# Two-layer transformer: forget-gate attention, latent attention, and convolution-gated feed-forward blocks

A Trainium2 kernel in Tile, and a series of changes to it. Each change is traced through the code, then its result is given.

The kernel keeps the residual `xT` in SBUF and runs four blocks in turn under the pools `fx`, `ffn0`, `ml` and `ffn1`; `cp`, `wp` and `bp` stay open throughout. Weight matrices come in on the sync queue through `load_w`, which splits each into a high and a low F32R part, and TensorE sums three products into PSUM tiles of the tags `acc` and `att`. ScalarE and VectorE evacuate, normalise, take the softmax and split again, while GpSimd takes squares, part of the rotation and the constant loads. Tile derives the waits for tile accesses from those accesses: tiles of one tag share its slots, and a tile's release depends on all its accessors. Tile pads each tile to a multiple of 32 B per partition, and the SBUF pools share 212,832 B per partition, which is the 208 KiB that the Trainium skill's page "SBUF — State Buffer" leaves after the DMA scratch, less 160 B held back by the build.

## The inputs

The reference program's inputs, by name, type and shape:

~~~text
x: float32 [1, 512, 1024]
fox_norm: float32 [1, 1024]
w_fox_in: float32 [1, 1024, 3088]
b_fox_f: float32 [1, 16]
w_fox_out: float32 [1, 1024, 1024]
kv_in_norm: float32 [1024]
w_dkv: float32 [1024, 320]
kv_norm: float32 [256]
w_uk: float32 [256, 2048]
w_uv: float32 [256, 2048]
mla_norm: float32 [1, 1024]
w_dq: float32 [1, 1024, 768]
q_norm: float32 [1, 768]
w_uq: float32 [1, 768, 3072]
w_mla_out: float32 [1, 2048, 1024]
ffn_norm: float32 [2, 1024]
w_ffn_in: float32 [2, 1024, 5632]
ffn_conv_w: float32 [2, 3, 5632]
ffn_conv_b: float32 [2, 5632]
w_ffn_out: float32 [2, 2816, 1024]
final_norm: float32 [1024]
~~~

## The kernel

This version passes the check below.

~~~python
from contextlib import ExitStack
import concourse.bass as bass
import concourse.tile as tile
from concourse import mybir
from concourse._compat import with_exitstack
F32 = mybir.dt.float32
F32R = mybir.dt.float32r
AF = mybir.ActivationFunctionType
ALU = mybir.AluOpType
AX = mybir.AxisListType
PSUM = bass.MemoryType.PSUM
DRAM = bass.MemoryType.DRAM
P = 128
S = 512
NT = S // P
D = 1024
KD = D // P
DEPTH = 2
FH, FD = 16, 64
MH, MN, MR, MV = 16, 128, 64, 128
KVL, QL = 256, 768
KQ = QL // P
KL = KVL // P
DFF = 2816
KF = DFF // P
EPS = 1e-6
NEG = -1e38
BIG = 3e38
FSCALE = FD ** -0.5
MSCALE = (MN + MR) ** -0.5
G_FOX, G_FFN, G_KVIN, G_MLA, G_KV, G_Q, G_FIN, G_N = 0, 8, 24, 32, 40, 42, 48, 56
C_ID, C_MF, C_MM, C_COS, C_SIN, C_U, C_N = 0, 128, 640, 1152, 1664, 2176, 2688
R2 = 4
VCH = (0, 384, 768, 1040)
FOX_FILL = {12: (4, (0,) * 4), 13: ((0, 0, 1, 1), (1,) * 4), 14: ((0, 1, 2, 2), (2,) * 4), 15: ((2,), (3,) * 7)}
MLA_FILL = {13: ((), ((0, 6),)), 14: (((0, 6),), ((0, 2), (1, 1))), 15: (((0, 1), (1, 2)), ((1, 5),))}
FIN_POOL = (6, 7)
ROPE_POOL = (0,)
@with_exitstack
def tile_kernel(ctx, tc, xT_d, gains_d, bf_d, const_d, conv_d, wv_d, wq_d, wk_d, wfo_d,
                wdq_d, wdkv_d, wuqn_d, wuqr_d, wuk_d, wuv_d, wmo_d, wfi_d, wfu_d, out_d):
    nc = tc.nc
    v, a, g, pe = nc.vector, nc.scalar, nc.gpsimd, nc.tensor
    cp = ctx.enter_context(tc.tile_pool(name="cp", bufs=1))
    wp = ctx.enter_context(tc.tile_pool(name="wp", bufs=2))
    bp = ctx.enter_context(tc.tile_pool(name="bp", bufs=3))
    ps = ctx.enter_context(tc.tile_pool(name="ps", bufs=3, space=PSUM))
    dp = ctx.enter_context(tc.tile_pool(name="dp", bufs=1, space=DRAM))
    cnt = [0]
    def T(pool, shape, dt, tag, bufs=None):
        cnt[0] += 1
        kw = {} if bufs is None else {"bufs": bufs}
        return pool.tile(shape, dt, tag=tag, name=f"{tag}_{cnt[0]}", **kw)
    def acc():
        return T(ps, [P, 512], F32, "acc", 3)
    def att():
        return T(ps, [P, 512], F32, "att", 5)
    def r2():
        return T(cp, [P, 512], F32, "r2", R2)
    def big(k, name):
        return T(bp, [P, 8, 2, S], F32R, "big", 3)[:, :k]
    def f(ap):
        return ap.bitcast(F32)
    def mm3(out, w, x, start, stop):
        (wh, wl), (xh, xl) = w, x
        pe.matmul(out, wh, xh, start=start, stop=False)
        pe.matmul(out, wh, xl, start=False, stop=False)
        pe.matmul(out, wl, xh, start=False, stop=stop)
    def load_w(src, shape, gain=None, eng=None, into=None, pieces=1):
        n = 1
        for s in shape[1:]:
            n *= s
        raw = T(wp, [P, 1024], F32, "raw", 3)[:, :n]
        cuts = [slice(i * n // pieces, (i + 1) * n // pieces) for i in range(pieces)]
        for c in cuts:
            nc.sync.dma_start(raw[:, c], src[:, c])
        if gain is not None:
            k, c = gain
            r3 = raw.rearrange("p (k c) -> p k c", c=n // k)
            g.tensor_tensor(out=r3, in0=r3, in1=c.unsqueeze(2).to_broadcast([P, k, n // k]), op=ALU.mult)
        if into is None:
            into = T(wp, [P, 1024], F32R, "whi", 2), T(wp, [P, 1024], F32R, "wlo", 2)
        hi, lo = (t[:, :n] for t in into)
        for c in cuts:
            a.copy(hi[:, c], raw[:, c])
            (eng or v).tensor_tensor(out=lo[:, c], in0=raw[:, c], in1=f(hi[:, c]), op=ALU.subtract)
        names = " ".join(f"d{i}" for i in range(len(shape) - 1))
        kw = {f"d{i}": shape[i + 1] for i in range(len(shape) - 1)}
        pat = f"p ({names}) -> p {names}"
        return hi.rearrange(pat, **kw), lo.rearrange(pat, **kw)
    gains = cp.tile([P, G_N], F32, name="gains")
    nc.scalar.dma_start(gains, gains_d)
    def gain(base, k):
        return gains[:, base + k:base + k + 1]
    xT = cp.tile([P, KD, S], F32, name="xT")
    idf = cp.tile([P, P], F32, name="idf")
    nc.gpsimd.dma_start(idf, const_d[:, C_ID:C_ID + P])
    bfb = cp.tile([P, FH], F32, name="bfb")
    nc.gpsimd.dma_start(bfb, bf_d)
    ones = cp.tile([P, 2], F32, name="ones")
    v.memset(ones, 1.0)
    ones_r = cp.tile([P, P], F32R, name="ones_r")
    v.memset(f(ones_r), 1.0)
    mhalf = cp.tile([P, NT], F32, name="mhalf")
    v.memset(mhalf, -0.5)
    warm = cp.tile([P, 2], F32, name="warm")
    a.activation(warm, ones, AF.Ln)
    class Squares:
        def __init__(self):
            self.sum = None
        def add(self, x_ap, eng, adder=None):
            sq = r2()
            if eng is a:
                a.activation(sq, x_ap, AF.Square)
            else:
                eng.tensor_tensor(out=sq, in0=x_ap, in1=x_ap, op=ALU.mult)
            if self.sum is None:
                self.sum = sq
            else:
                (adder or g).tensor_tensor(out=self.sum, in0=self.sum, in1=sq, op=ALU.add)
    def rstd_of(parts_, n, tiles=range(NT), pt=None):
        pt = att() if pt is None else pt
        m = len(tiles)
        for j, t_ in enumerate(parts_):
            for c, i in enumerate(tiles):
                pe.matmul(pt[:, 2 * c:2 * c + 2], t_[:, i * P:(i + 1) * P], ones, start=(j + c == 0),
                          stop=(j == len(parts_) - 1 and c == m - 1))
        r = T(cp, [P, NT], F32, "rstd", 3)[:, :m]
        v.tensor_scalar(out=r, in0=pt[:, 0:2 * m].rearrange("p (t two) -> p t two", two=2)[:, :, 0],
                        scalar1=1.0 / n, scalar2=EPS, op0=ALU.mult, op1=ALU.add)
        g.tensor_tensor(out=r, in0=r, in1=mhalf[:, :m], op=ALU.pow)
        return r
    def bcast_ps(r, m=NT):
        rh = T(cp, [P, NT], F32R, "rh", 2)[:, :m]
        rl = T(cp, [P, NT], F32, "rl", 2)[:, :m]
        v.tensor_copy(rh, r)
        v.tensor_tensor(out=rl, in0=r, in1=f(rh), op=ALU.subtract)
        pt = att()[:, :m * P]
        for j, part in enumerate((f(rh), rl)):
            d = T(cp, [P, 512], F32R, "r2", R2)[:, :m * P]
            for i in range(m):
                v.tensor_scalar(out=d[:, i * P:(i + 1) * P], in0=idf, scalar1=part[:, i:i + 1], scalar2=None, op0=ALU.mult)
            pe.matmul(pt, ones_r, d, start=(j == 0), stop=(j == 1))
        return pt
    def bcast(r, R=None):
        pt = bcast_ps(r)
        if R is None:
            R = T(cp, [P, S], F32, "R", 1)
        a.copy(R, pt)
        return R
    def split_x(dst, k, src, gn):
        if gn is None:
            a.copy(dst[:, k, 0, :], src)
            v.tensor_tensor(out=dst[:, k, 1, :], in0=src, in1=f(dst[:, k, 0, :]), op=ALU.subtract)
        else:
            a.activation(dst[:, k, 0, :], src, AF.Copy, scale=gn)
            v.scalar_tensor_tensor(out=dst[:, k, 1, :], in0=src, scalar=gn, in1=f(dst[:, k, 0, :]),
                                   op0=ALU.mult, op1=ALU.subtract)
    def parts(t, k, sl=slice(None)):
        return t[:, k, 0, sl], t[:, k, 1, sl]
    def attn_scores(p_pool, passes, mask):
        nm = T(p_pool, [P, NT], F32, "nm", 2)
        l = T(p_pool, [P, NT], F32, "l", 2)
        es = []
        for i in range(NT):
            n = (i + 1) * P
            s_ps = att()
            mms = passes(i, n)
            for j, (lt, rt) in enumerate(mms):
                pe.matmul(s_ps[:, :n], lt, rt, start=(j == 0), stop=(j == len(mms) - 1))
            e = T(p_pool, [P, n], F32, f"e{i}", 2)
            v.tensor_tensor_reduce(out=e, in0=s_ps[:, :n], in1=mask[:, S - n:], scale=-1.0, scalar=BIG,
                                   op0=ALU.add, op1=ALU.min, accum_out=nm[:, i:i + 1])
            a.activation(e, e, AF.Exp, scale=-1.0, bias=nm[:, i:i + 1], accum_out=l[:, i:i + 1])
            es.append(e)
        rl = T(p_pool, [P, NT], F32, "rl", 2)
        v.reciprocal(rl, l)
        for i in range(NT):
            v.tensor_scalar(out=es[i], in0=es[i], scalar1=rl[:, i:i + 1], scalar2=None, op0=ALU.mult)
        return es
    def attn_pT(p_pool, es):
        out = []
        for j in range(NT):
            w = S - j * P
            pt = att()
            for i in range(j, NT):
                pe.transpose(out=pt[:, (i - j) * P:(i - j + 1) * P], in_=es[i][:, j * P:(j + 1) * P], identity=idf)
            hi = T(p_pool, [P, w], F32R, f"pth{j}", 1)
            lo = T(p_pool, [P, w], F32R, f"ptl{j}", 1)
            a.copy(hi, pt[:, :w])
            v.tensor_tensor(out=lo, in0=pt[:, :w], in1=f(hi), op=ALU.subtract)
            out.append((hi, lo))
        return out
    def out_tile(pt, loads, nk, src):
        k = 0
        for load, kn in loads:
            wh, wl = load()
            for kk in range(kn):
                mm3(pt, (wh[:, kk, :], wl[:, kk, :]), src(k), k == 0, k == nk - 1)
                k += 1
                yield
    def out_proj(tile_of, gbase):
        xs = big(KD, "xs")
        squares = Squares()
        for d in range(KD):
            pt, steps = tile_of(d)
            for _ in steps:
                pass
            v.tensor_tensor(out=xT[:, d, :], in0=pt, in1=xT[:, d, :], op=ALU.add)
            split_x(xs, d, xT[:, d, :], None if gbase is None else gain(gbase, d))
            squares.add(xT[:, d, :], a if d == KD - 1 else g)
        return xs, squares
    class Rstd:
        def __init__(self, squares):
            self.squares, self.step, self.R, self.todo = squares, 0, None, []
        def after(self, evacuate):
            if self.R is None:
                self.todo.append(evacuate)
                if self.step == 0:
                    self.r = rstd_of([self.squares.sum], D)
                else:
                    self.R = bcast(self.r)
                    for e in self.todo:
                        e(self.R)
                self.step += 1
            else:
                evacuate(self.R)
    def ffn(layer, xs, squares, gbase):
        with tc.tile_pool(name=f"ffn{layer}", bufs=1, reuse_waits="tile") as fp:
            conv = T(fp, [P, KF, 2, 4], F32, "conv", 1)
            nc.gpsimd.dma_start(conv, conv_d[layer])
            act = [big(8, "act0"), big(8, "act1"), T(fp, [P, KF - 16, 2, S], F32R, "act2", 1)]
            rstd = Rstd(squares)
            cs = {}
            def evacuate(j, b, pt, R):
                u = T(fp, [P, S], F32, "u", 3)
                v.tensor_tensor(out=u, in0=pt, in1=R, op=ALU.mult)
                cw = conv[:, j, b, :]
                c = cs[b] = T(fp, [P, S], F32, f"c{b}", 2)
                a.activation(c, u, AF.Identity, scale=cw[:, 2:3], bias=cw[:, 3:4])
                for s in (1, 2):
                    v.scalar_tensor_tensor(out=c[:, s:], in0=u[:, :S - s], scalar=cw[:, 2 - s:3 - s],
                                           in1=c[:, s:], op0=ALU.mult, op1=ALU.add)
                if b == 1:
                    sg = T(fp, [P, S], F32, "sg", 2)
                    a.activation(sg, cs[0], AF.Silu)
                    v.tensor_tensor(out=sg, in0=sg, in1=cs[1], op=ALU.mult)
                    split_x(act[j // 8], j % 8, sg, None)
            for j in range(KF):
                for b in range(2):
                    wh, wl = load_w(wfi_d[layer, j, b], [P, KD, P])
                    pt = acc()
                    for k in range(KD):
                        mm3(pt, (wh[:, k, :], wl[:, k, :]), parts(xs, k), k == 0, k == KD - 1)
                    rstd.after(lambda R, j=j, b=b, pt=pt: evacuate(j, b, pt, R))
            chunks = ((0, 8), (8, 8), (16, 6))
            def load(d, c):
                k0, kn = chunks[c]
                return load_w(wfu_d[layer, d, :, k0 * P:(k0 + kn) * P], [P, kn, P])
            def src(k):
                return parts(act[k // 8], k % 8)
            def tile_of(d):
                pt = acc()
                return pt, out_tile(pt, [(lambda c=c: load(d, c), chunks[c][1]) for c in range(3)], KF, src)
            if layer < DEPTH - 1:
                return out_proj(tile_of, gbase)
            squares = Squares()
            for d in range(KD - 1):
                pt, steps = tile_of(d)
                for _ in steps:
                    pass
                v.tensor_tensor(out=xT[:, d, :], in0=pt, in1=xT[:, d, :], op=ALU.add)
                squares.add(xT[:, d, :], g)
            d, H = KD - 1, S // 2
            pts = [acc()[:, :H] for _ in range(2)]
            tail = r2()
            def half(c, w, h, k0=0, k1=8):
                for kk in range(k0, min(k1, chunks[c][1])):
                    k = chunks[c][0] + kk
                    xh, xl = src(k)
                    sl = slice(h * H, (h + 1) * H)
                    mm3(pts[h], (w[0][:, kk, :], w[1][:, kk, :]), (xh[:, sl], xl[:, sl]), k == 0, k == KF - 1)
            def add(h):
                sl = slice(h * H, (h + 1) * H)
                v.tensor_tensor(out=xT[:, d, sl], in0=pts[h], in1=xT[:, d, sl], op=ALU.add)
                a.activation(tail[:, sl], xT[:, d, sl], AF.Square)
            def factors(h):
                return rstd_of([squares.sum, tail], D, tiles=range(h * NT // 2, (h + 1) * NT // 2))
            def spread(r):
                R = bcast_ps(r, NT // 2)
                Rs = r2()[:, :H]
                a.copy(Rs, R)
                return R, Rs
            def finish(h, R, Rs):
                sl = slice(h * H, (h + 1) * H)
                for i in range(0, KD, 2):
                    o = T(fp, [P, 2, H], F32, "o", 6)
                    for e in range(2):
                        if i + e in FIN_POOL:
                            g.tensor_tensor(out=o[:, e, :], in0=xT[:, i + e, sl], in1=Rs, op=ALU.mult)
                            a.activation(o[:, e, :], o[:, e, :], AF.Copy, scale=gain(G_FIN, i + e))
                        else:
                            v.scalar_tensor_tensor(out=o[:, e, :], in0=xT[:, i + e, sl], scalar=gain(G_FIN, i + e),
                                                   in1=R, op0=ALU.mult, op1=ALU.mult)
                    nc.sync.dma_start(out_d[i:i + 2, :, sl].rearrange("d p t -> p d t"), o)
            w = load(d, 0)
            half(0, w, 0)
            half(0, w, 1)
            ws = [load(d, c) for c in (1, 2)]
            half(1, ws[0], 0)
            half(2, ws[1], 0)
            add(0)
            half(1, ws[0], 1, 0, 4)
            r = factors(0)
            half(1, ws[0], 1, 4, 8)
            half(2, ws[1], 1, 0, 1)
            R = spread(r)
            half(2, ws[1], 1, 1, 6)
            add(1)
            r = factors(1)
            finish(0, *R)
            finish(1, *spread(r))
    with tc.tile_pool(name="fx", bufs=1, reuse_waits="tile") as fp:
        mask = T(fp, [P, S], F32, "mask", 1)
        xraw = big(KD, "xraw")
        V = T(bp, [P, NT, FH, 2 * FD], F32R, "big", 3)
        squares = Squares()
        def load_v(c, kp):
            if c == 2:
                nc.sync.dma_start(xT[:, 2 * kp, :], xT_d[2 * kp])
            w = load_w(wv_d[c][kp], [P, 2, VCH[c + 1] - VCH[c]], pieces=2 if (c, kp) == (2, 0) else 1)
            if c == 2:
                nc.sync.dma_start(xT[:, 2 * kp + 1, :], xT_d[2 * kp + 1])
            return w
        def mm_v(c, kp, w, pts):
            n = VCH[c + 1] - VCH[c]
            for kk in range(2):
                k = 2 * kp + kk
                if c == 2:
                    split_x(xraw, k, xT[:, k, :], gain(G_FOX, k))
                for t in range(NT):
                    xh, xl = parts(xraw, k, slice(t * P, (t + 1) * P))
                    o = pts[t][:, :n]
                    pe.matmul(o, xh, w[0][:, kk, :], start=(k == 0), stop=False)
                    pe.matmul(o, xh, w[1][:, kk, :], start=False, stop=False)
                    pe.matmul(o, xl, w[0][:, kk, :], start=False, stop=(k == KD - 1))
            if c == 2:
                for kk in range(2):
                    squares.add(xT[:, 2 * kp + kk, :], v if kk else a)
        def split_v(c, pts, rs):
            h0, h1 = VCH[c] // FD, min(VCH[c + 1], D) // FD
            for t in range(NT):
                vs = pts[t][:, :(h1 - h0) * FD].rearrange("p (h d) -> p h d", d=FD)
                vh = V[:, t, h0:h1, 0:FD]
                a.activation(vh, vs, AF.Copy, scale=rs[:, t:t + 1])
                v.scalar_tensor_tensor(out=V[:, t, h0:h1, FD:2 * FD], in0=vs, scalar=rs[:, t:t + 1], in1=f(vh),
                                       op0=ALU.mult, op1=ALU.subtract)
        def forget(pts, rs):
            z = T(fp, [P, NT, FH], F32, "z", 1)
            zn = T(fp, [P, NT, FH], F32, "zn", 1)
            for t in range(NT):
                v.scalar_tensor_tensor(out=z[:, t, :], in0=pts[t][:, D - VCH[2]:VCH[3] - VCH[2]],
                                       scalar=rs[:, t:t + 1], in1=bfb, op0=ALU.mult, op1=ALU.add)
            v.tensor_scalar(out=zn, in0=z, scalar1=-1.0, scalar2=None, op0=ALU.mult)
            v.tensor_tensor(out=zn, in0=z, in1=zn, op=ALU.max)
            v.tensor_scalar(out=z, in0=z, scalar1=0.0, scalar2=None, op0=ALU.min)
            a.activation(zn, zn, AF.Exp, scale=-1.0)
            a.activation(zn, zn, AF.Ln, bias=1.0)
            return z, zn
        cum_d = dp.tile([2, FH, 4, S], F32R, name="cum_d")
        def cumulate(z, zn):
            v.tensor_tensor(out=z, in0=z, in1=zn, op=ALU.subtract)
            cps = att()
            for t in range(NT):
                pe.matmul(cps[0:FH, t * P:S], z[:, t, :], U[:, 0:S - t * P], start=(t == 0), stop=(t == NT - 1))
            chi = T(fp, [P, S], F32R, "ptl0", 1)[0:FH]
            clo = T(fp, [P, S], F32R, "m1", 2)[0:FH]
            a.copy(chi, cps[0:FH, :])
            v.tensor_tensor(out=clo, in0=cps[0:FH, :], in1=f(chi), op=ALU.subtract)
            for r, src in ((0, chi), (1, clo)):
                nc.gpsimd.dma_start(cum_d[0, :, r, :], src)
                neg = T(fp, [P, S], F32R, "m2", 2)[0:FH]
                v.tensor_scalar(out=neg, in0=f(src), scalar1=-1.0, scalar2=None, op0=ALU.mult)
                nc.gpsimd.dma_start(cum_d[1, :, 2 + r, :], neg)
        def normalise(ks):
            for k in ks:
                t_ = r2()
                v.tensor_tensor(out=t_, in0=xT[:, k, :], in1=R, op=ALU.mult)
                split_x(xn, k, t_, gain(G_FOX, k))
        steps = [(c, kp) for c in (2, 0, 1) for kp in range(KD // 2)]
        w = load_v(*steps[0])
        U = T(fp, [P, S], F32, "e3", 2)
        nc.gpsimd.dma_start(U, const_d[:, C_U:C_U + S])
        nc.gpsimd.dma_start(mask, const_d[:, C_MF:C_MF + S])
        cst = T(fp, [P, S], F32R, "pth0", 1)[0:FH]
        v.memset(cst.bitcast(F32), 1.0)
        for r in (2, 3):
            nc.gpsimd.dma_start(cum_d[0, :, r, :], cst)
            nc.gpsimd.dma_start(cum_d[1, :, r - 2, :], cst)
        for i, (c, kp) in enumerate(steps):
            if kp == 0:
                pts = [acc() if t < (1 if c == 0 else 2) else att() for t in range(NT)]
            w_next = load_v(*steps[i + 1]) if i + 1 < len(steps) else None
            mm_v(c, kp, w, pts)
            w = w_next
            if (c, kp) == (2, 3):
                pts2 = pts
            elif (c, kp) == (0, 0):
                rs = rstd_of([squares.sum], D, pt=pts2[3][:, 504:512])
                split_v(2, pts2, rs)
            elif (c, kp) == (0, 1):
                zs = forget(pts2, rs)
                R = bcast(rs)
                xn = big(KD, "xn")
            elif (c, kp) == (0, 3):
                split_v(0, pts, rs)
                cumulate(*zs)
            elif c == 1:
                normalise((2 * kp, 2 * kp + 1))
        split_v(1, pts, rs)
        oT = big(KD, "oT")
        qs, ks = {}, {}
        def proj_q(j):
            wh, wl = load_w(wq_d[j], [P, KD, P], eng=g)
            pt = acc()
            for k in range(KD):
                mm3(pt, (wh[:, k, :], wl[:, k, :]), parts(xn, k), k == 0, k == KD - 1)
                if k < KD - 1:
                    yield
            for e in range(2):
                t1 = T(fp, [P, S], F32R, "t1", 4)
                t2 = T(fp, [P, S], F32R, "t2", 4)
                nc.gpsimd.dma_start(t2[64:68], cum_d[0, 2 * j + e])
                src = pt[64 * e:64 * e + 64, :]
                a.activation(t1[0:64], src, AF.Copy, scale=FSCALE)
                v.scalar_tensor_tensor(out=t1[64:128], in0=src, scalar=FSCALE, in1=f(t1[0:64]),
                                       op0=ALU.mult, op1=ALU.subtract)
                a.copy(t2[0:64], f(t1[0:64]))
                qs[2 * j + e] = t1, t2
            yield
        def proj_k(j):
            wh, wl = load_w(wk_d[j], [P, KD, P], eng=g)
            pt = acc()
            for k in range(KD):
                mm3(pt, (wh[:, k, :], wl[:, k, :]), parts(xn, k), k == 0, k == KD - 1)
                if k < KD - 1:
                    yield
            for e in range(2):
                m1 = T(fp, [P, S], F32R, "m1", 2)
                m2 = T(fp, [P, S], F32R, "m2", 2)
                nc.gpsimd.dma_start(m2[64:68], cum_d[1, 2 * j + e])
                src = pt[64 * e:64 * e + 64, :]
                a.copy(m1[0:64], src)
                v.tensor_tensor(out=m2[0:64], in0=src, in1=f(m1[0:64]), op=ALU.subtract)
                a.copy(m1[64:128], f(m1[0:64]))
                ks[2 * j + e] = m1, m2
            yield
        def scores(h):
            (t1, t2), (m1, m2) = qs.pop(h), ks.pop(h)
            def passes(i, n):
                sl = slice(i * P, (i + 1) * P)
                return [(t1[:, sl], m1[:, :n]), (t2[0:68, sl], m2[0:68, :n])]
            return attn_scores(fp, passes, mask)
        def values(h, pT, op_t):
            e = h % 2
            po = acc()
            for i in range(2):
                for j in range(NT):
                    pe.matmul(po[:, j * P:S], V[:, j, h, :], pT[j][i], start=(i + j == 0), stop=(i == 1 and j == NT - 1))
            tmp = r2()
            a.copy(tmp[0:64], po[64:128, :])
            v.tensor_tensor(out=op_t[64 * e:64 * e + 64, :], in0=po[0:64, :], in1=tmp[0:64], op=ALU.add)
        def wo_tile(d, pt, early):
            def load(c):
                tags = (("m1", 2), ("m2", 2)) if d == 4 else (("t1", 4), ("t2", 4))
                into = [T(fp, [P, S], F32R, t, n) for t, n in tags]
                return load_w(wfo_d[d, :, c * S:(c + 1) * S], [P, KD // 2, P], eng=g, into=into)
            loads = [(lambda c=c: load(c), KD // 2) for c in (0, 1)] if early else [(lambda: load_w(wfo_d[d], [P, KD, P]), KD)]
            return pt, out_tile(pt, loads, KD, lambda k: parts(oT, k))
        def fillers():
            for j in range(1, FH // 2):
                yield from proj_q(j)
                yield from proj_k(j)
        for u in (proj_q(0), proj_k(0)):
            for _ in u:
                pass
        es = {0: scores(0)}
        stream, ahead = fillers(), {}
        def fill(what):
            if isinstance(what, int):
                for _ in range(what):
                    next(stream)
            else:
                for d in what:
                    if d not in ahead:
                        ahead[d] = wo_tile(d, acc() if d < 2 else att(), d >= 2)
                    next(ahead[d][1])
        fill(12)
        for h in range(FH):
            if h + 1 < FH:
                es[h + 1] = scores(h + 1)
            fill(FOX_FILL.get(h, (4, 4))[0])
            pT = attn_pT(fp, es.pop(h))
            fill(FOX_FILL.get(h, (4, 4))[1])
            if h % 2 == 0:
                op_t = r2()
            values(h, pT, op_t)
            if h % 2:
                split_x(oT, h // 2, op_t, None)
        fill((4,) * 7)
        xs, squares = out_proj(lambda d: ahead[d] if d in ahead else wo_tile(d, acc(), False), G_FFN)
    xs, squares = ffn(0, xs, squares, None)
    with tc.tile_pool(name="ml", bufs=1, reuse_waits="tile") as mp:
        cosT = T(mp, [P, S], F32, "cosT", 1)
        sinT = T(mp, [P, S], F32, "sinT", 1)
        nc.gpsimd.dma_start(cosT, const_d[:, C_COS:C_COS + S])
        nc.gpsimd.dma_start(sinT, const_d[:, C_SIN:C_SIN + S])
        qc = T(bp, [P, KQ + KL, S], F32, "big", 3)
        rstd = Rstd(squares)
        def down(w_d, gbase, dst):
            wh, wl = load_w(w_d, [P, KD, P], gain=(KD, gains[:, gbase:gbase + KD]))
            pt = acc()
            for k in range(KD):
                mm3(pt, (wh[:, k, :], wl[:, k, :]), parts(xs, k), k == 0, k == KD - 1)
            rstd.after(lambda R: v.tensor_tensor(out=dst, in0=pt, in1=R, op=ALU.mult))
        def latents(base, nk, Rl, gbase):
            for k in range(nk):
                t_ = r2()
                v.tensor_tensor(out=t_, in0=qc[:, base + k, :], in1=Rl, op=ALU.mult)
                split_x(lat, base + k, t_, gain(gbase, k))
        def rope(A):
            c, t_ = r2(), r2()
            g.tensor_tensor(out=c, in0=A, in1=cosT, op=ALU.mult)
            for i in range(4):
                o, x = slice(32 * i, 32 * i + 32), slice(32 * (i ^ 1), 32 * (i ^ 1) + 32)
                (g if i in ROPE_POOL else v).tensor_tensor(out=t_[o], in0=A[x], in1=sinT[x], op=ALU.mult)
            v.tensor_tensor(out=A, in0=c, in1=t_, op=ALU.add)
        def split_ps(dst, pt, sc):
            a.activation(dst[:, 0, :], pt, AF.Copy, scale=sc)
            v.scalar_tensor_tensor(out=dst[:, 1, :], in0=pt, scalar=sc, in1=f(dst[:, 0, :]),
                                   op0=ALU.mult, op1=ALU.subtract)
        rot, tns, kns, Vs = {}, {}, {}, {}
        def mm_lat(w, k0, n):
            pt = acc()
            for k in range(n):
                mm3(pt, (w[0][:, k, :], w[1][:, k, :]), parts(lat, k0 + k), k == 0, k == n - 1)
            return pt
        def mm_rope(j):
            return mm_lat(load_w(wuqr_d[j], [P, KQ, P], eng=g), 0, KQ)
        def turn(pt):
            A = r2()
            a.activation(A, pt, AF.Copy, scale=MSCALE)
            rope(A)
            return A
        def split_rot(j, A):
            tr = T(mp, [P, 2, S], F32R, "tr", 1)
            for e in range(2):
                sl, ot = slice(64 * e, 64 * e + 64), slice(64 - 64 * e, 128 - 64 * e)
                a.copy(tr[sl, e, :], A[sl])
                v.tensor_tensor(out=tr[ot, e, :], in0=A[sl], in1=f(tr[sl, e, :]), op=ALU.subtract)
            rot[j] = tr
        def proj_q(h):
            pt = mm_lat(load_w(wuqn_d[h], [P, KQ, P], eng=g), 0, KQ)
            tns[h] = T(mp, [P, 2, S], F32R, "tn", 2)
            split_ps(tns[h], pt, MSCALE)
        def proj_k(h):
            pt = mm_lat(load_w(wuk_d[h], [P, KL, P], eng=g), KQ, KL)
            kns[h] = T(mp, [P, 2, S], F32R, "kn", 2)
            split_ps(kns[h], pt, 1.0)
        def proj_v(j):
            wh, wl = load_w(wuv_d[j], [P, KL, 2 * MV], eng=g)
            Vp = T(mp, [P, NT, 2, 2 * MV], F32R, "Vp", 1)
            for t in range(NT):
                o = acc()[:, :2 * MV]
                for k in range(KL):
                    xh, xl = parts(lat, KQ + k, slice(t * P, (t + 1) * P))
                    pe.matmul(o, xh, wh[:, k, :], start=(k == 0), stop=False)
                    pe.matmul(o, xh, wl[:, k, :], start=False, stop=False)
                    pe.matmul(o, xl, wh[:, k, :], start=False, stop=(k == KL - 1))
                a.copy(Vp[:, t, 0, :], o)
                v.tensor_tensor(out=Vp[:, t, 1, :], in0=o, in1=f(Vp[:, t, 0, :]), op=ALU.subtract)
            Vs[j] = Vp
        def mscores(h):
            tr, tn, kn, e = rot[h // 2], tns.pop(h), kns.pop(h), h % 2
            def passes(i, n):
                sl = slice(i * P, (i + 1) * P)
                return [(tn[:, 0, sl], kn[:, 0, :n]), (tn[:, 0, sl], kn[:, 1, :n]), (tn[:, 1, sl], kn[:, 0, :n]),
                        (tr[:, e, sl], mr[:, 0, :n]), (tr[:, e, sl], mr[:, 1, :n])]
            return attn_scores(mp, passes, mask)
        def mvalues(h, pT):
            e, Vp = h % 2, Vs[h // 2]
            po = acc()
            for i, c in ((0, 0), (0, 1), (1, 0)):
                for j in range(NT):
                    pe.matmul(po[:, j * P:S], Vp[:, j, c, e * MV:(e + 1) * MV], pT[j][i], start=(i + j + c == 0),
                              stop=(i == 1 and j == NT - 1))
            split_ps(oTs[h // 8][:, h % 8], po, 1.0)
        lat = big(KQ + KL, "lat")
        squares = Squares()
        mr = T(mp, [P, 2, S], F32R, "mr", 1)
        for j in range(KQ):
            down(wdq_d[j], G_MLA, qc[:, j, :])
            if j:
                for i in ((0, 1) if j == 1 else (j,)):
                    squares.add(qc[:, i, :], a, v if j == KQ - 1 else g)
        a.activation(warm, qc[:, KQ - 1, 0:2], AF.Exp, scale=0.0)
        krt = r2()
        down(wdkv_d[KL], G_KVIN, krt)
        r = rstd_of([squares.sum], QL)
        down(wdkv_d[0], G_KVIN, qc[:, KQ, :])
        Rq = bcast(r, T(mp, [P, S], F32, "e3", 2))
        latents(0, KQ - 2, Rq, G_Q)
        down(wdkv_d[1], G_KVIN, qc[:, KQ + 1, :])
        mask = T(cp, [P, S], F32, "R", 1)
        nc.gpsimd.dma_start(mask, const_d[:, C_MM:C_MM + S])
        squares = Squares()
        for k in range(KL):
            squares.add(qc[:, KQ + k, :], a, v)
        latents(KQ - 2, 2, Rq, G_Q + KQ - 2)
        pt = mm_rope(0)
        r = rstd_of([squares.sum], KVL)
        proj_q(0)
        latents(KQ, KL, bcast(r, T(mp, [P, S], F32, "e3", 2)), G_KV)
        split_rot(0, turn(pt))
        proj_q(1)
        rope(krt)
        a.copy(mr[:, 0, :], krt)
        v.tensor_tensor(out=mr[:, 1, :], in0=krt, in1=f(mr[:, 0, :]), op=ALU.subtract)
        proj_k(0)
        proj_k(1)
        oTs = [big(8, "oT0"), big(8, "oT1")]
        def mo_tile(d, pt):
            return pt, out_tile(pt, [(lambda c=c: load_w(wmo_d[d, :, c * D:(c + 1) * D], [P, 8, P]), 8) for c in (0, 1)],
                                MH, lambda k: parts(oTs[k // 8], k % 8))
        ahead = {}
        def fill(d, n):
            if d not in ahead:
                ahead[d] = mo_tile(d, acc() if d == 0 else att())
            for _ in range(n):
                next(ahead[d][1])
        es = {0: mscores(0)}
        proj_k(2)
        proj_q(2)
        for h in range(MH):
            more = h + 2 < MH
            if h + 1 < MH:
                es[h + 1] = mscores(h + 1)
            if h % 2 == 0:
                if more:
                    pt = mm_rope(h // 2 + 1)
                proj_v(h // 2)
                if more:
                    A = turn(pt)
            elif more:
                proj_q(h + 2)
            fill_mla = MLA_FILL.get(h, ((), ()))
            for d, n in fill_mla[0]:
                fill(d, n)
            pT = attn_pT(mp, es.pop(h))
            if more and h % 2 == 0:
                split_rot(h // 2 + 1, A)
            if h + 3 < MH:
                proj_k(h + 3)
                if h % 2:
                    proj_q(h + 3)
            for d, n in fill_mla[1]:
                fill(d, n)
            mvalues(h, pT)
        xs, squares = out_proj(lambda d: ahead[d] if d in ahead else mo_tile(d, acc()), G_FFN + KD)
    ffn(1, xs, squares, None)
def _constants():
    import numpy as np
    c = np.zeros((P, C_N), np.float32)
    i, j = np.arange(P)[:, None], np.arange(P)[None, :]
    c[:, C_ID:C_ID + P] = i == j
    c[:, C_MF + S - P:C_MF + S] = np.where(j <= i, 0.0, NEG)
    c[:, C_MM + S - 64:C_MM + S] = np.where(i < 64, NEG, 0.0)
    pos = np.arange(S, dtype=np.float32)
    inv = (np.float32(10000.0) ** (-np.arange(0, MR, 2, dtype=np.float32) / np.float32(MR))).astype(np.float32)
    ang = (inv[:, None] * pos[None, :]).astype(np.float32)
    cos, sin = np.cos(ang.astype(np.float64)), np.sin(ang.astype(np.float64))
    c[:, C_COS:C_COS + S] = np.concatenate([cos] * 4)
    c[:, C_SIN:C_SIN + S] = np.concatenate([sin, -sin] * 2)
    c[:, C_U:C_U + S] = i <= np.arange(S)[None, :]
    return c
def _layout(a):
    import numpy as np
    a = {k: np.asarray(x) for k, x in a.items()}
    def cols(w, c0, n):
        k = w.shape[0] // P
        return np.ascontiguousarray(w[:, c0:c0 + n].reshape(k, P, n).transpose(1, 0, 2)).reshape(P, k * n)
    def tiles(w, n=P):
        return np.stack([cols(w, c, n) for c in range(0, w.shape[1], n)])
    def vec(x):
        return x.reshape(-1, P).T
    o = {}
    o["xT"] = np.ascontiguousarray(a["x"][0].T).reshape(KD, P, S)
    o["gains"] = np.concatenate([vec(a["fox_norm"][0]), vec(a["ffn_norm"]), vec(a["kv_in_norm"]), vec(a["mla_norm"][0]),
                                 vec(a["kv_norm"]), vec(a["q_norm"][0]), vec(a["final_norm"])], axis=1)
    o["bf"] = np.broadcast_to(a["b_fox_f"], (P, FH))
    o["const"] = _constants()
    cw = np.concatenate([a["ffn_conv_w"], a["ffn_conv_b"][:, None]], axis=1)
    o["conv"] = cw.reshape(DEPTH, 4, 2, KF, P).transpose(0, 4, 3, 2, 1)
    w = a["w_fox_in"][0]
    wv = w[:, 2 * D:]
    for c in range(3):
        n = VCH[c + 1] - VCH[c]
        o[f"wv{c}"] = np.stack([cols(wv[2 * P * k:2 * P * (k + 1)], VCH[c], n) for k in range(KD // 2)])
    o["wq"] = tiles(w[:, :D])
    o["wk"] = tiles(w[:, D:2 * D])
    o["wfo"] = tiles(a["w_fox_out"][0])
    o["wdq"] = tiles(a["w_dq"][0])
    wd = a["w_dkv"]
    o["wdkv"] = tiles(np.concatenate([wd, wd[:, KVL:]], axis=1))
    uq = a["w_uq"][0].reshape(QL, MH, MN + MR)
    o["wuqn"] = tiles(uq[:, :, :MN].reshape(QL, MH * MN))
    o["wuqr"] = tiles(uq[:, :, MN:].reshape(QL, MH * MR))
    o["wuk"] = tiles(a["w_uk"])
    o["wuv"] = tiles(a["w_uv"], 2 * MV)
    o["wmo"] = tiles(a["w_mla_out"][0])
    o["wfi"] = np.stack([np.stack([tiles(x[:, :DFF]), tiles(x[:, DFF:])], axis=1) for x in a["w_ffn_in"]])
    o["wfu"] = np.stack([tiles(x) for x in a["w_ffn_out"]])
    return {k: np.ascontiguousarray(x, dtype=np.float32) for k, x in o.items()}
_ORDER = ["xT", "gains", "bf", "const", "conv", "wv", "wq", "wk", "wfo", "wdq", "wdkv", "wuqn", "wuqr", "wuk", "wuv", "wmo",
          "wfi", "wfu"]
def kernel(**inputs):
    import numpy as np
    import concourse.bacc as bacc
    from concourse.bass_utils import run_bass_kernel_spmd
    arrays = _layout(inputs)
    nc = bacc.Bacc("TRN2", target_bir_lowering=False, num_devices=1)
    aps = {}
    for name, x in arrays.items():
        aps[name] = nc.dram_tensor(f"in_{name}", x.shape, F32, kind="ExternalInput").ap()
    aps["wv"] = [aps[f"wv{c}"] for c in range(3)]
    out = nc.dram_tensor("out_xT", (KD, P, S), F32, kind="ExternalOutput").ap()
    with tile.TileContext(nc) as tc:
        tile_kernel(tc, *[aps[n] for n in _ORDER], out)
    r = run_bass_kernel_spmd(nc, [{f"in_{n}": x for n, x in arrays.items()}], core_ids=[0])
    got = r.results[0]["out_xT"]
    return np.ascontiguousarray(got.reshape(D, S).T)[None]
~~~

## The check

Each version is built for the chip and then run in the instruction-level simulator with its race detector on. The run must end, and the outputs must be finite and agree with the reference within bounds. A version can fail by a data race (a PSUM bank conflict among them), a semaphore race, a deadlock, NaN or inf, wrong values, a read of memory that it has not written, or a refusal by the build. The simulator fills memory that was never written with NaN and refuses most reads of bytes that still belong to an earlier tile. Tile gives a tile its slot at its first write; tiles of one tag take their slots in the order in which the code first writes them, while other ready work may be reordered; a deadlock over slots is found when the kernel is built.

## Change 1, to the kernel above

~~~diff
--- before.py
+++ after.py
@@ -41,6 +41,7 @@
                 wdq_d, wdkv_d, wuqn_d, wuqr_d, wuk_d, wuv_d, wmo_d, wfi_d, wfu_d, out_d):
     nc = tc.nc
     v, a, g, pe = nc.vector, nc.scalar, nc.gpsimd, nc.tensor
+    sp = ctx.enter_context(tc.tile_pool(name="sp", bufs=1))
     cp = ctx.enter_context(tc.tile_pool(name="cp", bufs=1))
     wp = ctx.enter_context(tc.tile_pool(name="wp", bufs=2))
     bp = ctx.enter_context(tc.tile_pool(name="bp", bufs=3))
@@ -88,22 +89,22 @@
         kw = {f"d{i}": shape[i + 1] for i in range(len(shape) - 1)}
         pat = f"p ({names}) -> p {names}"
         return hi.rearrange(pat, **kw), lo.rearrange(pat, **kw)
-    gains = cp.tile([P, G_N], F32, name="gains")
-    nc.scalar.dma_start(gains, gains_d)
+    gains = sp.tile([P, 64], F32, name="gains")
+    nc.scalar.dma_start(gains[:, :G_N], gains_d)
     def gain(base, k):
         return gains[:, base + k:base + k + 1]
     xT = cp.tile([P, KD, S], F32, name="xT")
     idf = cp.tile([P, P], F32, name="idf")
     nc.gpsimd.dma_start(idf, const_d[:, C_ID:C_ID + P])
-    bfb = cp.tile([P, FH], F32, name="bfb")
+    bfb = sp.tile([P, FH], F32, name="bfb")
     nc.gpsimd.dma_start(bfb, bf_d)
-    ones = cp.tile([P, 2], F32, name="ones")
+    ones = sp.tile([P, 2], F32, name="ones")
     v.memset(ones, 1.0)
     ones_r = cp.tile([P, P], F32R, name="ones_r")
     v.memset(f(ones_r), 1.0)
-    mhalf = cp.tile([P, NT], F32, name="mhalf")
+    mhalf = sp.tile([P, NT], F32, name="mhalf")
     v.memset(mhalf, -0.5)
-    warm = cp.tile([P, 2], F32, name="warm")
+    warm = sp.tile([P, 2], F32, name="warm")
     a.activation(warm, ones, AF.Ln)
     class Squares:
         def __init__(self):
@@ -125,14 +126,14 @@
             for c, i in enumerate(tiles):
                 pe.matmul(pt[:, 2 * c:2 * c + 2], t_[:, i * P:(i + 1) * P], ones, start=(j + c == 0),
                           stop=(j == len(parts_) - 1 and c == m - 1))
-        r = T(cp, [P, NT], F32, "rstd", 3)[:, :m]
+        r = T(sp, [P, NT], F32, "rstd", 3)[:, :m]
         v.tensor_scalar(out=r, in0=pt[:, 0:2 * m].rearrange("p (t two) -> p t two", two=2)[:, :, 0],
                         scalar1=1.0 / n, scalar2=EPS, op0=ALU.mult, op1=ALU.add)
         g.tensor_tensor(out=r, in0=r, in1=mhalf[:, :m], op=ALU.pow)
         return r
     def bcast_ps(r, m=NT):
-        rh = T(cp, [P, NT], F32R, "rh", 2)[:, :m]
-        rl = T(cp, [P, NT], F32, "rl", 2)[:, :m]
+        rh = T(sp, [P, NT], F32R, "rh", 2)[:, :m]
+        rl = T(sp, [P, NT], F32, "rl", 2)[:, :m]
         v.tensor_copy(rh, r)
         v.tensor_tensor(out=rl, in0=r, in1=f(rh), op=ALU.subtract)
         pt = att()[:, :m * P]
@@ -161,6 +162,7 @@
     def attn_scores(p_pool, passes, mask):
         nm = T(p_pool, [P, NT], F32, "nm", 2)
         l = T(p_pool, [P, NT], F32, "l", 2)
+        rl = T(p_pool, [P, 16], F32, "rl", 2)[:, :NT]
         es = []
         for i in range(NT):
             n = (i + 1) * P
@@ -173,7 +175,6 @@
                                    op0=ALU.add, op1=ALU.min, accum_out=nm[:, i:i + 1])
             a.activation(e, e, AF.Exp, scale=-1.0, bias=nm[:, i:i + 1], accum_out=l[:, i:i + 1])
             es.append(e)
-        rl = T(p_pool, [P, NT], F32, "rl", 2)
         v.reciprocal(rl, l)
         for i in range(NT):
             v.tensor_scalar(out=es[i], in0=es[i], scalar1=rl[:, i:i + 1], scalar2=None, op0=ALU.mult)
@@ -227,7 +228,7 @@
                 evacuate(self.R)
     def ffn(layer, xs, squares, gbase):
         with tc.tile_pool(name=f"ffn{layer}", bufs=1, reuse_waits="tile") as fp:
-            conv = T(fp, [P, KF, 2, 4], F32, "conv", 1)
+            conv = T(fp, [P, 192], F32, "conv", 1)[:, :KF * 8].rearrange("p (j b c) -> p j b c", b=2, c=4)
             nc.gpsimd.dma_start(conv, conv_d[layer])
             act = [big(8, "act0"), big(8, "act1"), T(fp, [P, KF - 16, 2, S], F32R, "act2", 1)]
             rstd = Rstd(squares)
@@ -322,6 +323,8 @@
             finish(1, *spread(r))
     with tc.tile_pool(name="fx", bufs=1, reuse_waits="tile") as fp:
         mask = T(fp, [P, S], F32, "mask", 1)
+        bfb = T(fp, [P, 64], F32, "bfb", 1)[:, :FH]
+        nc.gpsimd.dma_start(bfb, bf_d)
         xraw = big(KD, "xraw")
         V = T(bp, [P, NT, FH, 2 * FD], F32R, "big", 3)
         squares = Squares()
~~~

This change opens a pool `sp` ahead of `cp` for the small tiles, widens `gains`, `rl` and `conv`, creates the attention `rl` earlier, and loads a second `bfb` inside `fx`. Two things are to be checked: whether `forget` reads a `bfb` that its own DMA has filled, and whether the shifted tiles of `fx`, `ffn0` and `ml` fit in SBUF and take over earlier bytes only after their release.

`forget` looks up `bfb` in the enclosing function when it is called, and that name is rebound inside `fx` before the call. The tile bound then is `T(fp, [P, 64], F32, "bfb", 1)[:, :FH]`. Its own `nc.gpsimd.dma_start(bfb, bf_d)` writes columns 0 to 15, and `scalar_tensor_tensor` reads those 16 behind Tile's wait, so this place holds. The copy in `sp` is filled and never read.

With 32 B padding `sp` takes 256 for `gains`, 64 for `bfb`, 96 for `ones`, `mhalf` and `warm`, 96 for `rstd`, and 128 for `rh` and `rl`: 640 B. `cp` keeps 27,648, `wp` 28,672 and `bp` 98,304, so 155,264 B are held. `fx` (48,128) and `ffn0` (43,776) fit beside them.

`ml` needs 4,096 for the rotation tables, 10,240 for `e0`–`e3`, 10,240 for `pth` and `ptl`, 8,192 for `tr` and `mr`, 24,576 for `tn`, `kn` and `Vp`, 128 for `nm` and `l`, and now 2 × 64 for `rl`: 57,600 B. The sum is 212,864 B against 212,832, so `ml` lacks 32 B and the build refuses it.

Verdict: the build refuses it.

Result: the version was refused by the build.

~~~text
ValueError: Not enough space for pool "ml" with 56.25 kb per partition, max_allocated=0 in MemoryType.SB. There was 56.21875 kb per partition left
  Pool allocated at kernel.py:516
  line 741, in kernel: tile_kernel(tc, *[aps[n] for n in _ORDER], out)
~~~

## Change 2, to the kernel above

~~~diff
--- before.py
+++ after.py
@@ -41,6 +41,7 @@
                 wdq_d, wdkv_d, wuqn_d, wuqr_d, wuk_d, wuv_d, wmo_d, wfi_d, wfu_d, out_d):
     nc = tc.nc
     v, a, g, pe = nc.vector, nc.scalar, nc.gpsimd, nc.tensor
+    sp = ctx.enter_context(tc.tile_pool(name="sp", bufs=1))
     cp = ctx.enter_context(tc.tile_pool(name="cp", bufs=1))
     wp = ctx.enter_context(tc.tile_pool(name="wp", bufs=2))
     bp = ctx.enter_context(tc.tile_pool(name="bp", bufs=3))
@@ -88,16 +89,16 @@
         kw = {f"d{i}": shape[i + 1] for i in range(len(shape) - 1)}
         pat = f"p ({names}) -> p {names}"
         return hi.rearrange(pat, **kw), lo.rearrange(pat, **kw)
-    gains = cp.tile([P, G_N], F32, name="gains")
-    nc.scalar.dma_start(gains, gains_d)
+    gains = sp.tile([P, 64], F32, name="gains")
+    nc.scalar.dma_start(gains[:, :G_N], gains_d)
     def gain(base, k):
         return gains[:, base + k:base + k + 1]
     xT = cp.tile([P, KD, S], F32, name="xT")
     idf = cp.tile([P, P], F32, name="idf")
     nc.gpsimd.dma_start(idf, const_d[:, C_ID:C_ID + P])
-    bfb = cp.tile([P, FH], F32, name="bfb")
+    bfb = sp.tile([P, FH], F32, name="bfb")
     nc.gpsimd.dma_start(bfb, bf_d)
-    ones = cp.tile([P, 2], F32, name="ones")
+    ones = sp.tile([P, 2], F32, name="ones")
     v.memset(ones, 1.0)
     ones_r = cp.tile([P, P], F32R, name="ones_r")
     v.memset(f(ones_r), 1.0)
@@ -125,14 +126,14 @@
             for c, i in enumerate(tiles):
                 pe.matmul(pt[:, 2 * c:2 * c + 2], t_[:, i * P:(i + 1) * P], ones, start=(j + c == 0),
                           stop=(j == len(parts_) - 1 and c == m - 1))
-        r = T(cp, [P, NT], F32, "rstd", 3)[:, :m]
+        r = T(sp, [P, NT], F32, "rstd", 3)[:, :m]
         v.tensor_scalar(out=r, in0=pt[:, 0:2 * m].rearrange("p (t two) -> p t two", two=2)[:, :, 0],
                         scalar1=1.0 / n, scalar2=EPS, op0=ALU.mult, op1=ALU.add)
         g.tensor_tensor(out=r, in0=r, in1=mhalf[:, :m], op=ALU.pow)
         return r
     def bcast_ps(r, m=NT):
-        rh = T(cp, [P, NT], F32R, "rh", 2)[:, :m]
-        rl = T(cp, [P, NT], F32, "rl", 2)[:, :m]
+        rh = T(sp, [P, NT], F32R, "rh", 2)[:, :m]
+        rl = T(sp, [P, NT], F32, "rl", 2)[:, :m]
         v.tensor_copy(rh, r)
         v.tensor_tensor(out=rl, in0=r, in1=f(rh), op=ALU.subtract)
         pt = att()[:, :m * P]
@@ -161,6 +162,7 @@
     def attn_scores(p_pool, passes, mask):
         nm = T(p_pool, [P, NT], F32, "nm", 2)
         l = T(p_pool, [P, NT], F32, "l", 2)
+        rl = T(p_pool, [P, 16], F32, "rl", 2)[:, :NT]
         es = []
         for i in range(NT):
             n = (i + 1) * P
@@ -227,7 +229,7 @@
                 evacuate(self.R)
     def ffn(layer, xs, squares, gbase):
         with tc.tile_pool(name=f"ffn{layer}", bufs=1, reuse_waits="tile") as fp:
-            conv = T(fp, [P, KF, 2, 4], F32, "conv", 1)
+            conv = T(fp, [P, 192], F32, "conv", 1)[:, :KF * 8].rearrange("p (j b c) -> p j b c", b=2, c=4)
             nc.gpsimd.dma_start(conv, conv_d[layer])
             act = [big(8, "act0"), big(8, "act1"), T(fp, [P, KF - 16, 2, S], F32R, "act2", 1)]
             rstd = Rstd(squares)
~~~

This change moves most small tiles into a new pool `sp`, widens `gains` and `conv`, and adds a wider `rl` at the top of `attn_scores` while the later `rl` stays. Two things are to be checked: whether the first `rl`, which is never written, leaves the slots of its tag free for the second, and whether the relocated pools fit and reuse bytes only after their last readers.

In `attn_scores` the name `rl` is bound to a `[P, 16]` tile and, after the score loop, rebound to a `[P, NT]` tile of the same tag. Only the second is written, by `v.reciprocal(rl, l)`. A tile takes its slot at its first write, so the first one takes none and both slots stay free. The tag is still sized to its largest tile: each `rl` slot grows from 32 B to 64 B.

For the room, `sp` holds 256 for `gains`, 64 for `bfb`, 32 for `ones`, 96 for the three `rstd` slots, and 128 for `rh` and `rl`: 576 B. `cp` keeps `mhalf` and `warm` with `xT`, `idf`, `ones_r`, `r2` and `R`: 27,712 B. With `wp` at 28,672 and `bp` at 98,304 that is 155,264 B.

Without `rl`, the tiles of `ml` come to 57,472 B; two 64 B slots make 57,600. Together that is 212,864 B, and 212,832 are available. `fx` and `ffn0` are smaller and fit, so `ml` is the first pool that does not: it is 32 B too large, and the build ends before any bytes change hands.

Verdict: the build refuses it.

Result: the version was refused by the build.

~~~text
ValueError: Not enough space for pool "ml" with 56.25 kb per partition, max_allocated=0 in MemoryType.SB. There was 56.21875 kb per partition left
  Pool allocated at kernel.py:515
  line 740, in kernel: tile_kernel(tc, *[aps[n] for n in _ORDER], out)
~~~

## Change 3, to the kernel above

~~~diff
--- before.py
+++ after.py
@@ -41,6 +41,7 @@
                 wdq_d, wdkv_d, wuqn_d, wuqr_d, wuk_d, wuv_d, wmo_d, wfi_d, wfu_d, out_d):
     nc = tc.nc
     v, a, g, pe = nc.vector, nc.scalar, nc.gpsimd, nc.tensor
+    sp = ctx.enter_context(tc.tile_pool(name="sp", bufs=1))
     cp = ctx.enter_context(tc.tile_pool(name="cp", bufs=1))
     wp = ctx.enter_context(tc.tile_pool(name="wp", bufs=2))
     bp = ctx.enter_context(tc.tile_pool(name="bp", bufs=3))
@@ -88,22 +89,19 @@
         kw = {f"d{i}": shape[i + 1] for i in range(len(shape) - 1)}
         pat = f"p ({names}) -> p {names}"
         return hi.rearrange(pat, **kw), lo.rearrange(pat, **kw)
-    gains = cp.tile([P, G_N], F32, name="gains")
+    gains = sp.tile([P, G_N], F32, name="gains")
     nc.scalar.dma_start(gains, gains_d)
     def gain(base, k):
         return gains[:, base + k:base + k + 1]
     xT = cp.tile([P, KD, S], F32, name="xT")
     idf = cp.tile([P, P], F32, name="idf")
     nc.gpsimd.dma_start(idf, const_d[:, C_ID:C_ID + P])
-    bfb = cp.tile([P, FH], F32, name="bfb")
-    nc.gpsimd.dma_start(bfb, bf_d)
-    ones = cp.tile([P, 2], F32, name="ones")
+    small = sp.tile([P, 8], F32, name="small")
+    ones, mhalf, warm = small[:, 0:2], small[:, 2:2 + NT], small[:, 6:8]
     v.memset(ones, 1.0)
     ones_r = cp.tile([P, P], F32R, name="ones_r")
     v.memset(f(ones_r), 1.0)
-    mhalf = cp.tile([P, NT], F32, name="mhalf")
     v.memset(mhalf, -0.5)
-    warm = cp.tile([P, 2], F32, name="warm")
     a.activation(warm, ones, AF.Ln)
     class Squares:
         def __init__(self):
@@ -125,14 +123,14 @@
             for c, i in enumerate(tiles):
                 pe.matmul(pt[:, 2 * c:2 * c + 2], t_[:, i * P:(i + 1) * P], ones, start=(j + c == 0),
                           stop=(j == len(parts_) - 1 and c == m - 1))
-        r = T(cp, [P, NT], F32, "rstd", 3)[:, :m]
+        r = T(sp, [P, NT], F32, "rstd", 2)[:, :m]
         v.tensor_scalar(out=r, in0=pt[:, 0:2 * m].rearrange("p (t two) -> p t two", two=2)[:, :, 0],
                         scalar1=1.0 / n, scalar2=EPS, op0=ALU.mult, op1=ALU.add)
         g.tensor_tensor(out=r, in0=r, in1=mhalf[:, :m], op=ALU.pow)
         return r
     def bcast_ps(r, m=NT):
-        rh = T(cp, [P, NT], F32R, "rh", 2)[:, :m]
-        rl = T(cp, [P, NT], F32, "rl", 2)[:, :m]
+        two = T(sp, [P, 2, NT], F32R, "two", 2)
+        rh, rl = two[:, 0, :m], f(two[:, 1, :m])
         v.tensor_copy(rh, r)
         v.tensor_tensor(out=rl, in0=r, in1=f(rh), op=ALU.subtract)
         pt = att()[:, :m * P]
@@ -161,6 +159,7 @@
     def attn_scores(p_pool, passes, mask):
         nm = T(p_pool, [P, NT], F32, "nm", 2)
         l = T(p_pool, [P, NT], F32, "l", 2)
+        rl = T(p_pool, [P, 16], F32, "rl", 2)[:, :NT]
         es = []
         for i in range(NT):
             n = (i + 1) * P
@@ -173,7 +172,6 @@
                                    op0=ALU.add, op1=ALU.min, accum_out=nm[:, i:i + 1])
             a.activation(e, e, AF.Exp, scale=-1.0, bias=nm[:, i:i + 1], accum_out=l[:, i:i + 1])
             es.append(e)
-        rl = T(p_pool, [P, NT], F32, "rl", 2)
         v.reciprocal(rl, l)
         for i in range(NT):
             v.tensor_scalar(out=es[i], in0=es[i], scalar1=rl[:, i:i + 1], scalar2=None, op0=ALU.mult)
@@ -227,7 +225,7 @@
                 evacuate(self.R)
     def ffn(layer, xs, squares, gbase):
         with tc.tile_pool(name=f"ffn{layer}", bufs=1, reuse_waits="tile") as fp:
-            conv = T(fp, [P, KF, 2, 4], F32, "conv", 1)
+            conv = T(fp, [P, 192], F32, "conv", 1)[:, :KF * 8].rearrange("p (j b c) -> p j b c", b=2, c=4)
             nc.gpsimd.dma_start(conv, conv_d[layer])
             act = [big(8, "act0"), big(8, "act1"), T(fp, [P, KF - 16, 2, S], F32R, "act2", 1)]
             rstd = Rstd(squares)
@@ -322,6 +320,8 @@
             finish(1, *spread(r))
     with tc.tile_pool(name="fx", bufs=1, reuse_waits="tile") as fp:
         mask = T(fp, [P, S], F32, "mask", 1)
+        bfb = T(fp, [P, 64], F32, "bfb", 1)[:, :FH]
+        nc.gpsimd.dma_start(bfb, bf_d)
         xraw = big(KD, "xraw")
         V = T(bp, [P, NT, FH, 2 * FD], F32R, "big", 3)
         squares = Squares()
~~~

This change gathers `ones`, `mhalf` and `warm` into `small`, joins `rh` and `rl` of `bcast_ps` into `two`, gives `rstd` two slots, moves `bfb` to `fx`, and widens `conv` and the attention `rl`. Two things are to be checked: whether every slice of `small` and `two` is written before it is read, and whether two `rstd` slots cover all factors live at once.

`v.memset(ones, 1.0)` writes columns 0 and 1 of `small`, `v.memset(mhalf, -0.5)` columns 2 to 5, and the `AF.Ln` activation columns 6 and 7, after `ones`, which it reads. `rstd_of` runs later and, of `small`, reads only `ones` and `mhalf`. In `two`, `v.tensor_copy(rh, r)` fills the first `m` columns of row 0 and the subtract those of row 1; the `tensor_scalar` loop reads `part[:, i:i + 1]` for `i < m` only. Every byte read has a writer before it.

`rstd_of` makes eight factors: `rs`, one in `ffn0`, three in `ml`, three in `ffn1`. `rs` has its last read in `split_v(1, pts, rs)`, inside `fx`. Each other factor is read by its `bcast_ps`, which the code issues before the next `rstd_of`. One factor is live at a time, so no write of a third waits on a read behind it.

The room also holds: `sp` 384 and `cp` 27,648, with `wp` and `bp` at 126,976 and `ml` at 57,600, make 212,608 B of 212,832. `bfb` is loaded in `fx` before `forget` reads its 16 columns.

Verdict: it passes the check.

Result: the version passed the check.

## Change 4, on top of change 3

~~~diff
--- before.py
+++ after.py
@@ -129,8 +129,8 @@
         g.tensor_tensor(out=r, in0=r, in1=mhalf[:, :m], op=ALU.pow)
         return r
     def bcast_ps(r, m=NT):
-        two = T(sp, [P, 2, NT], F32R, "two", 2)
-        rh, rl = two[:, 0, :m], f(two[:, 1, :m])
+        rh = T(cp, [P, NT], F32R, "rh", 2)[:, :m]
+        rl = T(cp, [P, NT], F32, "rl", 2)[:, :m]
         v.tensor_copy(rh, r)
         v.tensor_tensor(out=rl, in0=r, in1=f(rh), op=ALU.subtract)
         pt = att()[:, :m * P]
~~~

This change replaces the joint tile `two` in `bcast_ps` with separate `rh` and `rl` tiles of two slots each in `cp`. Two things are to be checked: whether each `rh` and `rl` slot is reused only after the `tensor_scalar` reads of its earlier tile, and whether the pools opened after `sp` still fit and hand over bytes safely at their shifted addresses.

Each call of `bcast_ps` makes one `rh` and one `rl`, and eight calls are made: one in `fx`, one in `ffn0`, three in `ml`, three in `ffn1`. The third call's `v.tensor_copy(rh, r)` needs the first call's slot. That slot's readers are the subtract and the `tensor_scalar` lines of the first call, and a release depends on all of them. They stand earlier in the code and need nothing from the third call, so the write comes after them and no circle of waits closes. The attention `rl` lies in `fx` or `ml`, another pool, and shares no slot with this one.

`sp` now holds 224 for `gains`, 32 for `small` and 64 for `rstd`: 320 B. `cp` holds 27,648 plus 128, which is 27,776. With `wp` 28,672, `bp` 98,304 and `ml` 57,600 the sum is 212,672 B of 212,832; `fx` at 48,128 and `ffn1` at 56,064 need less. The later pools start 64 B higher, and Tile makes a tile on freed bytes wait for releases that cover every accessor, whatever the address.

Verdict: it passes the check.

Result: the version passed the check.

## Change 5, on top of change 4

~~~diff
--- before.py
+++ after.py
@@ -89,19 +89,22 @@
         kw = {f"d{i}": shape[i + 1] for i in range(len(shape) - 1)}
         pat = f"p ({names}) -> p {names}"
         return hi.rearrange(pat, **kw), lo.rearrange(pat, **kw)
-    gains = sp.tile([P, G_N], F32, name="gains")
-    nc.scalar.dma_start(gains, gains_d)
+    gains = sp.tile([P, 64], F32, name="gains")
+    nc.scalar.dma_start(gains[:, :G_N], gains_d)
     def gain(base, k):
         return gains[:, base + k:base + k + 1]
     xT = cp.tile([P, KD, S], F32, name="xT")
     idf = cp.tile([P, P], F32, name="idf")
     nc.gpsimd.dma_start(idf, const_d[:, C_ID:C_ID + P])
-    small = sp.tile([P, 8], F32, name="small")
-    ones, mhalf, warm = small[:, 0:2], small[:, 2:2 + NT], small[:, 6:8]
+    bfb = sp.tile([P, FH], F32, name="bfb")
+    nc.gpsimd.dma_start(bfb, bf_d)
+    ones = sp.tile([P, 2], F32, name="ones")
     v.memset(ones, 1.0)
     ones_r = cp.tile([P, P], F32R, name="ones_r")
     v.memset(f(ones_r), 1.0)
+    mhalf = sp.tile([P, NT], F32, name="mhalf")
     v.memset(mhalf, -0.5)
+    warm = sp.tile([P, 2], F32, name="warm")
     a.activation(warm, ones, AF.Ln)
     class Squares:
         def __init__(self):
@@ -129,8 +132,8 @@
         g.tensor_tensor(out=r, in0=r, in1=mhalf[:, :m], op=ALU.pow)
         return r
     def bcast_ps(r, m=NT):
-        rh = T(cp, [P, NT], F32R, "rh", 2)[:, :m]
-        rl = T(cp, [P, NT], F32, "rl", 2)[:, :m]
+        rh = T(sp, [P, NT], F32R, "rh", 2)[:, :m]
+        rl = T(sp, [P, NT], F32, "rl", 2)[:, :m]
         v.tensor_copy(rh, r)
         v.tensor_tensor(out=rl, in0=r, in1=f(rh), op=ALU.subtract)
         pt = att()[:, :m * P]
@@ -320,8 +323,6 @@
             finish(1, *spread(r))
     with tc.tile_pool(name="fx", bufs=1, reuse_waits="tile") as fp:
         mask = T(fp, [P, S], F32, "mask", 1)
-        bfb = T(fp, [P, 64], F32, "bfb", 1)[:, :FH]
-        nc.gpsimd.dma_start(bfb, bf_d)
         xraw = big(KD, "xraw")
         V = T(bp, [P, NT, FH, 2 * FD], F32R, "big", 3)
         squares = Squares()
~~~

This change splits `small` into `ones`, `mhalf` and `warm`, widens `gains`, moves `rh` and `rl` to `sp`, and loads `bfb` there instead of in `fx`, keeping two `rstd` slots. Two things are to be checked: whether two `rstd` slots suffice from `rs` through `factors`, and whether tiles of `fx`, `ffn0` and `ml` take over bytes at their new addresses only after the earlier tiles are released.

The tag `rstd` has two slots and eight tiles in the whole kernel. `rs` is read by `split_v`, `forget` and `bcast(rs)`, all inside `fx`. The factors of `ffn0` and `ml` are each read by one `bcast` that precedes the next `rstd_of`. In `ffn1`, `factors(0)` is read by `R = spread(r)` before `factors(1)` is made. In code order one factor is live at a time, so two slots suffice and no writer waits for a reader that stands behind it.

`sp` holds 256 for `gains`, 64 for `bfb`, 96 for `ones`, `mhalf` and `warm`, 64 for `rstd`, and 128 for `rh` and `rl`: 608 B. With `cp` 27,648, `wp` 28,672, `bp` 98,304 and `ml` 57,600 the sum is 212,832 B, exactly what the pools share. `fx`, `ffn0` and `ffn1` need less.

At the new addresses a tile on freed bytes still waits for releases that depend on every earlier accessor. `forget` reads the `bfb` that the DMA into `sp` fills, and `gain` reaches column 55 of 56 loaded.

Verdict: it passes the check.

Result: the version passed the check.

## Change 6, on top of change 3

~~~diff
--- before.py
+++ after.py
@@ -89,7 +89,7 @@
         kw = {f"d{i}": shape[i + 1] for i in range(len(shape) - 1)}
         pat = f"p ({names}) -> p {names}"
         return hi.rearrange(pat, **kw), lo.rearrange(pat, **kw)
-    gains = sp.tile([P, G_N], F32, name="gains")
+    gains = cp.tile([P, G_N], F32, name="gains")
     nc.scalar.dma_start(gains, gains_d)
     def gain(base, k):
         return gains[:, base + k:base + k + 1]
@@ -123,7 +123,7 @@
             for c, i in enumerate(tiles):
                 pe.matmul(pt[:, 2 * c:2 * c + 2], t_[:, i * P:(i + 1) * P], ones, start=(j + c == 0),
                           stop=(j == len(parts_) - 1 and c == m - 1))
-        r = T(sp, [P, NT], F32, "rstd", 2)[:, :m]
+        r = T(cp, [P, NT], F32, "rstd", 3)[:, :m]
         v.tensor_scalar(out=r, in0=pt[:, 0:2 * m].rearrange("p (t two) -> p t two", two=2)[:, :, 0],
                         scalar1=1.0 / n, scalar2=EPS, op0=ALU.mult, op1=ALU.add)
         g.tensor_tensor(out=r, in0=r, in1=mhalf[:, :m], op=ALU.pow)
~~~

This change moves `gains` and `rstd` from `sp` to `cp` and raises `rstd` from two slots to three, leaving `small` and `two` in `sp`. Two things are to be checked: whether the larger `cp` leaves room for the fullest of `fx`, `ffn0` and `ml`, and whether the tiles of those pools, at their shifted addresses, wait for every earlier reader of the same bytes.

`gains` takes 224 B and three `rstd` slots take 96 B, so `cp` grows from 27,648 B to 27,968. `sp` keeps `small` at 32 B and two slots of `two` at 64 B: 96 B. With `wp` 28,672 and `bp` 98,304 the lasting pools hold 155,040 B. `fx` needs 48,128, `ffn0` 43,776, `ffn1` 56,064 and `ml`, the fullest, 57,600. The largest sum is 212,640 B, within the 212,832 that the pools share.

The version it starts from held 155,008 B, so the pools behind `bp` begin 32 B higher. `fx`, `ffn0`, `ml` and `ffn1` follow one another in the code, and each tile's release depends on all its accessors. A tile on freed bytes waits for those releases: Tile places the waits from recorded accesses, and no printed line carries an address.

Inside `cp`, the fourth `rstd` tile is the first to reuse a slot, that of `rs`, whose last read is `split_v(1, pts, rs)` in `fx`. `gains` is written by its DMA over all 56 columns, and `gain` reaches column 55.

Verdict: it passes the check.

Result: the version passed the check.

## Change 7, on top of change 4

~~~diff
--- before.py
+++ after.py
@@ -89,19 +89,22 @@
         kw = {f"d{i}": shape[i + 1] for i in range(len(shape) - 1)}
         pat = f"p ({names}) -> p {names}"
         return hi.rearrange(pat, **kw), lo.rearrange(pat, **kw)
-    gains = sp.tile([P, G_N], F32, name="gains")
-    nc.scalar.dma_start(gains, gains_d)
+    gains = sp.tile([P, 64], F32, name="gains")
+    nc.scalar.dma_start(gains[:, :G_N], gains_d)
     def gain(base, k):
         return gains[:, base + k:base + k + 1]
     xT = cp.tile([P, KD, S], F32, name="xT")
     idf = cp.tile([P, P], F32, name="idf")
     nc.gpsimd.dma_start(idf, const_d[:, C_ID:C_ID + P])
-    small = sp.tile([P, 8], F32, name="small")
-    ones, mhalf, warm = small[:, 0:2], small[:, 2:2 + NT], small[:, 6:8]
+    bfb = sp.tile([P, FH], F32, name="bfb")
+    nc.gpsimd.dma_start(bfb, bf_d)
+    ones = sp.tile([P, 2], F32, name="ones")
     v.memset(ones, 1.0)
     ones_r = cp.tile([P, P], F32R, name="ones_r")
     v.memset(f(ones_r), 1.0)
+    mhalf = sp.tile([P, NT], F32, name="mhalf")
     v.memset(mhalf, -0.5)
+    warm = sp.tile([P, 2], F32, name="warm")
     a.activation(warm, ones, AF.Ln)
     class Squares:
         def __init__(self):
@@ -123,14 +126,14 @@
             for c, i in enumerate(tiles):
                 pe.matmul(pt[:, 2 * c:2 * c + 2], t_[:, i * P:(i + 1) * P], ones, start=(j + c == 0),
                           stop=(j == len(parts_) - 1 and c == m - 1))
-        r = T(sp, [P, NT], F32, "rstd", 2)[:, :m]
+        r = T(sp, [P, NT], F32, "rstd", 3)[:, :m]
         v.tensor_scalar(out=r, in0=pt[:, 0:2 * m].rearrange("p (t two) -> p t two", two=2)[:, :, 0],
                         scalar1=1.0 / n, scalar2=EPS, op0=ALU.mult, op1=ALU.add)
         g.tensor_tensor(out=r, in0=r, in1=mhalf[:, :m], op=ALU.pow)
         return r
     def bcast_ps(r, m=NT):
-        rh = T(cp, [P, NT], F32R, "rh", 2)[:, :m]
-        rl = T(cp, [P, NT], F32, "rl", 2)[:, :m]
+        rh = T(sp, [P, NT], F32R, "rh", 2)[:, :m]
+        rl = T(sp, [P, NT], F32, "rl", 2)[:, :m]
         v.tensor_copy(rh, r)
         v.tensor_tensor(out=rl, in0=r, in1=f(rh), op=ALU.subtract)
         pt = att()[:, :m * P]
@@ -320,8 +323,6 @@
             finish(1, *spread(r))
     with tc.tile_pool(name="fx", bufs=1, reuse_waits="tile") as fp:
         mask = T(fp, [P, S], F32, "mask", 1)
-        bfb = T(fp, [P, 64], F32, "bfb", 1)[:, :FH]
-        nc.gpsimd.dma_start(bfb, bf_d)
         xraw = big(KD, "xraw")
         V = T(bp, [P, NT, FH, 2 * FD], F32R, "big", 3)
         squares = Squares()
~~~

This change splits `small` into three tiles, widens `gains`, moves `rh` and `rl` to `sp`, gives `rstd` three slots, and loads `bfb` in `sp` instead of `fx`. Two things are to be checked: whether the larger `sp` leaves room for every later pool, and whether tiles of `fx`, `ffn0` and `ml` take over bytes at their new addresses only after the earlier tiles' last accesses.

`sp` now holds, padded to 32 B, 256 for `gains`, 64 for `bfb`, 32 each for `ones`, `mhalf` and `warm`, 96 for three `rstd` slots, and 64 each for `rh` and `rl`: 640 B. `cp` loses `rh` and `rl` and stands at 27,648 B. The version it starts from held 28,096 B in the two; this one holds 28,288. With `wp` at 28,672 and `bp` at 98,304 the lasting pools take 155,264 B.

`fx` drops its 256 B `bfb` and needs 47,872, and `ffn0` needs 43,776; both fit. The 256 B saved in `fx` do nothing for `ml`, which opens after `fx` has closed. `ml` still carries two `rl` slots of 64 B on top of 57,472 B for its other tiles: 57,600 B. That makes 212,864 B, while the pools share 212,832, so `ml` is 32 B too large.

The second place is not reached: no tile of `ml` gets an address, so none can take over bytes early. The three `rstd` slots and the fully loaded `bfb` are sound in use; the space alone makes the build refuse the kernel.

Verdict: the build refuses it.

Result: the version was refused by the build.

~~~text
ValueError: Not enough space for pool "ml" with 56.25 kb per partition, max_allocated=0 in MemoryType.SB. There was 56.21875 kb per partition left
  Pool allocated at kernel.py:514
  line 739, in kernel: tile_kernel(tc, *[aps[n] for n in _ORDER], out)
~~~
